# Norm phase: order of the parameter-vector transpose, its evacuation from PSUM and the normalising of the last token tile

A Trainium2 kernel in raw Bass, reviewed for correctness before it was run.

## The reference

~~~python
import jax, jax.numpy as jnp
from jax import lax
import numpy as np
D_MODEL = 1024
BATCH = 1
SEQ = 512
DEPTH = 1
CHUNK = 64
Q_BLOCK = 128
N_BRANCH = 3
ATTN_HEADS = 8
ATTN_HEAD_DIM = 64
ATTN_WIDTH = ATTN_HEADS * ATTN_HEAD_DIM
POOL_WINDOWS = (2, 4, 8, 16)
POOL_GROUPS = 4
POOL_WIDTH = 512
POOL_GROUP_DIM = POOL_WIDTH // POOL_GROUPS
CONV_WIDTH = 512
CONV_K = 3
FFN_HIDDEN = -(-(8 * D_MODEL) // (3 * 256)) * 256
RMS_EPS = 1e-6
NEG_INF = -1e30
IN_SPLITS = (ATTN_WIDTH, ATTN_WIDTH, ATTN_WIDTH, ATTN_HEADS, POOL_WIDTH,
             CONV_WIDTH, CONV_WIDTH, CONV_WIDTH, N_BRANCH * D_MODEL)
IN_COLS = sum(IN_SPLITS)
IN_SPLIT_POINTS = tuple(int(p) for p in np.cumsum(IN_SPLITS)[:-1])
kernel_name = "hybrid_fox_pool_shortconv_gated_block"
def rms_norm(x, g):
    xf = x.astype(jnp.float32)
    y = xf * lax.rsqrt(jnp.mean(xf * xf, axis=-1, keepdims=True) + RMS_EPS)
    return (y * g.astype(jnp.float32)).astype(x.dtype)
def forgetting_attention(q, k, v, f_logit, b_f):
    B, S, H, Dh = q.shape
    log_f = jax.nn.log_sigmoid((f_logit + b_f).astype(jnp.float32))
    F = jnp.cumsum(log_f, axis=1)
    F_k = F.transpose(0, 2, 1)
    nblk = S // Q_BLOCK
    q_blocks = q.reshape(B, nblk, Q_BLOCK, H, Dh).swapaxes(0, 1)
    F_q_blocks = F.reshape(B, nblk, Q_BLOCK, H).swapaxes(0, 1)
    q_pos_blocks = jnp.arange(S, dtype=jnp.int32).reshape(nblk, Q_BLOCK)
    k_pos = jnp.arange(S, dtype=jnp.int32)
    scale = Dh ** -0.5
    def one_block(args):
        q_i, F_q_i, pos_i = args
        logits = jnp.einsum('bqhd,bkhd->bhqk', q_i, k).astype(jnp.float32) * scale
        decay = F_q_i.transpose(0, 2, 1)[..., :, None] - F_k[..., None, :]
        mask = k_pos[None, :] <= pos_i[:, None]
        logits = jnp.where(mask, logits + decay, NEG_INF)
        p = jax.nn.softmax(logits, axis=-1)
        return jnp.einsum('bhqk,bkhd->bqhd', p.astype(v.dtype), v)
    out = lax.map(one_block, (q_blocks, F_q_blocks, q_pos_blocks))
    return out.swapaxes(0, 1).reshape(B, S, H * Dh)
def multiscale_pool(u, pool_w, pool_scale):
    B, S, C = u.shape
    uf = u.astype(jnp.float32)
    c0 = jnp.pad(jnp.cumsum(uf, axis=1), ((0, 0), (1, 0), (0, 0)))
    n_avail = jnp.arange(1, S + 1, dtype=jnp.float32)[:, None]
    outs = []
    for g, w in enumerate(POOL_WINDOWS):
        sl = slice(g * POOL_GROUP_DIM, (g + 1) * POOL_GROUP_DIM)
        cg = c0[..., sl]
        lag = jnp.pad(cg, ((0, 0), (w, 0), (0, 0)))[:, :S + 1]
        mean = (cg - lag)[:, 1:] / jnp.minimum(n_avail, float(w))
        outs.append(mean - uf[..., sl])
    d = jnp.stack(outs, axis=2).astype(u.dtype)
    y = jnp.einsum('bsgc,gcd->bsgd', d, pool_w).reshape(B, S, C)
    return y * pool_scale
def short_gated_conv(v, gate_b, gate_c, conv_w):
    C = v.shape[-1]
    z = gate_c * v
    y = lax.conv_general_dilated(z, conv_w[:, None, :], window_strides=(1,),
                                 padding=[(CONV_K - 1, 0)],
                                 dimension_numbers=('NWC', 'WIO', 'NWC'),
                                 feature_group_count=C)
    return gate_b * y
def setup_inputs(seed: int = 0) -> dict:
    key = jax.random.key(seed)
    ks = jax.random.split(key, 18)
    f32 = jnp.float32
    def nrm(k, shape, fan_in):
        return jax.random.normal(k, shape, f32) * (fan_in ** -0.5)
    return {
        "x": jax.random.normal(ks[0], (BATCH, SEQ, D_MODEL), f32),
        "attn_norm": 1.0 + 0.05 * jax.random.normal(ks[1], (DEPTH, D_MODEL), f32),
        "w_in": nrm(ks[2], (DEPTH, D_MODEL, IN_COLS), D_MODEL),
        "b_forget": jax.random.uniform(ks[3], (DEPTH, ATTN_HEADS), f32, 1.0, 4.0),
        "b_gate": 0.1 * jax.random.normal(ks[4], (DEPTH, N_BRANCH * D_MODEL), f32),
        "w_proj_attn": nrm(ks[5], (DEPTH, ATTN_WIDTH, D_MODEL), ATTN_WIDTH),
        "pool_w": nrm(ks[6], (DEPTH, POOL_GROUPS, POOL_GROUP_DIM, POOL_GROUP_DIM), POOL_GROUP_DIM),
        "pool_scale": 1.0 + 0.1 * jax.random.normal(ks[7], (DEPTH, POOL_WIDTH), f32),
        "w_proj_pool": nrm(ks[8], (DEPTH, POOL_WIDTH, D_MODEL), POOL_WIDTH),
        "conv_w": nrm(ks[9], (DEPTH, CONV_K, CONV_WIDTH), CONV_K),
        "w_proj_conv": nrm(ks[10], (DEPTH, CONV_WIDTH, D_MODEL), CONV_WIDTH),
        "w_out": nrm(ks[11], (DEPTH, D_MODEL, D_MODEL), D_MODEL),
        "ffn_norm": 1.0 + 0.05 * jax.random.normal(ks[12], (DEPTH, D_MODEL), f32),
        "w_gate_up": nrm(ks[13], (DEPTH, D_MODEL, 2 * FFN_HIDDEN), D_MODEL),
        "w_down": nrm(ks[14], (DEPTH, FFN_HIDDEN, D_MODEL), FFN_HIDDEN),
        "final_norm": 1.0 + 0.05 * jax.random.normal(ks[15], (D_MODEL,), f32),
    }
def reference(x, attn_norm, w_in, b_forget, b_gate, w_proj_attn, pool_w, pool_scale,
              w_proj_pool, conv_w, w_proj_conv, w_out, ffn_norm, w_gate_up, w_down,
              final_norm):
    B, S, D = x.shape
    for l in range(DEPTH):
        h = rms_norm(x, attn_norm[l])
        proj = h @ w_in[l]
        q, k, v, f_logit, u, cv, cb, cc, g = jnp.split(proj, IN_SPLIT_POINTS, axis=-1)
        heads = (B, S, ATTN_HEADS, ATTN_HEAD_DIM)
        y_a = forgetting_attention(q.reshape(heads), k.reshape(heads), v.reshape(heads),
                                   f_logit, b_forget[l]) @ w_proj_attn[l]
        y_b = multiscale_pool(u, pool_w[l], pool_scale[l]) @ w_proj_pool[l]
        y_c = short_gated_conv(cv, cb, cc, conv_w[l]) @ w_proj_conv[l]
        gates = jax.nn.sigmoid(g + b_gate[l]).reshape(B, S, N_BRANCH, D)
        mixed = gates[..., 0, :] * y_a + gates[..., 1, :] * y_b + gates[..., 2, :] * y_c
        x = x + mixed @ w_out[l]
        h = rms_norm(x, ffn_norm[l])
        a, b = jnp.split(h @ w_gate_up[l], 2, axis=-1)
        x = x + (jax.nn.silu(a) * b) @ w_down[l]
    return rms_norm(x, final_norm)
_drawn_inputs = setup_inputs
def setup_inputs(seed=0):
    import zlib
    import numpy as np
    out = dict(_drawn_inputs(seed))
    spreads = {}
    factors = {}
    for name, (base, spread) in spreads.items():
        noise = np.random.default_rng([zlib.crc32(name.encode()), seed]).standard_normal(out[name].shape)
        drawn = base * np.exp(spread * noise) if base else spread * noise
        out[name] = __import__('jax').numpy.asarray(drawn.astype(out[name].dtype))
    for name, factor in factors.items():
        out[name] = (out[name] * factor).astype(out[name].dtype)
    return out
~~~

## The kernel before

This version passed the check below.

Parts that the change does not touch are left out, as marked.

~~~python
from contextlib import ExitStack
import concourse.bass as bass
from concourse import mybir
ALU = mybir.AluOpType
ACT = mybir.ActivationFunctionType
F32 = mybir.dt.float32
F32R = mybir.dt.float32r
I32 = mybir.dt.int32
AX_X = mybir.AxisListType.X
P = 128
SLOTS = 3
UB = 8
EPS = 1e-6
NEG_INF = -1e30
STAGES = [("norm", 1, 0), ("front", 1, 5), ("pair", 4, 6), ("mix", 1, 6), ("rounds", 1, 90),
          ("out", 1, 8),
          ("ffn_first", 1, 2), ("ffn_head", 1, 6), ("turns", 1, 105),
          ("ffn_last", 1, 6), ("down", 1, 77)]
ROUNDS = [(0, 2)] + [(i, br) for i in range(1, 4) for br in range(3)]
PER_ROUND = 9
PARTS, LOADS = PER_ROUND * len(ROUNDS), 3 * len(ROUNDS)
LATER = ("out", "ffn_first", "ffn_head", "turns")
TURNS = range(4, 19)
PER_TURN = 7
TURN_LOADS = 2 * len(TURNS)
LAST_STAGES = ("ffn_last", "down")
RAISED = {
# ... lines 28 to 73 left out
def hybrid_block(nc, x, attn_norm, w_in, b_forget, b_gate, w_proj_attn, pool_w, pool_scale,
# ... lines 75 to 77 left out
    S, D = x.shape
    H = b_forget.shape[1]
    AW = w_proj_attn.shape[1]
    HD = AW // H
    FH = w_down.shape[1]
    TB, DB, WB, FB = S // P, D // P, AW // P, FH // P
    POOL_WINDOWS = (2, 4, 8, 16)
    PAD = max(POOL_WINDOWS)
    SCALE = float(HD) ** -0.5
# ... lines 87 to 89 left out
    COL_Q, COL_K, COL_V, COL_F = 0, AW, 2 * AW, 3 * AW
    COL_U = COL_F + H
    COL_CV, COL_CB, COL_CC = COL_U + AW, COL_U + 2 * AW, COL_U + 3 * AW
    COL_G = COL_U + 4 * AW
    V_ATTN, V_FFN, V_GATE = 0, DB, 2 * DB
    V_SCALE = V_GATE + 3 * DB
    V_CONV = V_SCALE + WB
    N_VECS = V_CONV + conv_k * WB
    with ExitStack() as ctx:
        def sb(name, shape, dt=F32):
            return ctx.enter_context(nc.sbuf_tensor(name, shape, dt))
        def sem(name):
            return ctx.enter_context(nc.semaphore(name))
# ... lines 103 to 111 left out
        OPERANDS_AT = 16512
        COLS = (DB + FB) * 2 * S + S
# ... lines 114 to 120 left out
        TAIL = 2 * DB * S + 6 * WB * S + 2 * DB * S
# ... lines 122 to 127 left out
        WIDE_AT = 2 * DB * S + 3 * 9 * 2 * P
        wide = nc.alloc_sbuf_tensor_at("wide", [P, DB * S], F32, offset=OPERANDS_AT + 4 * WIDE_AT)
        x2_kept = nc.dram_tensor("x2_kept", [S, D], F32, kind="Internal").ap()
# ... lines 131 to 145 left out
        H_HI, H_LO = opnd(0, DB)
        BR = [opnd(2 * DB * S + 2 * WB * S * b, WB) for b in range(3)]
# ... lines 148 to 150 left out
        VV = [T0 + 8 * S, T0 + 9 * S]
        PT_AT = [0, 4 * P, 7 * P, 9 * P]
        PT_COLS = 11 * P
        PT = [(T0 + 10 * S + 2 * PT_COLS * a, T0 + 10 * S + 2 * PT_COLS * a + PT_COLS)
              for a in range(2)]
        DF = [(PT[0][0] + S * j, PT[0][0] + S * (j + 1)) for j in (0, 2)]
        PW_HI, PW_LO = PT[0][0] + 4 * S, PT[0][0] + 5 * S
        MX_HI, MX_LO = opnd(T0, DB)
        HID = 2 * DB * S
        VECS_AT, WARM = S - P, 20
        POOL_MAP = ((5, 1, 1), (6, 1, 1), (7, 1, 1), (5, 2, 2))
# ... lines 162 to 209 left out
        VT, CV, CB, CY, PV_LO, PV = 0, 1, 2, 3, 4, 5
        HALF = D // 2
        ACC = 4
        PARTS_AT, ROUNDS_AT = stage_of("rounds")[0], stage_of("rounds")[0] % SLOTS
        B11, B21, PRJ_A, T2, T1, T3, B22, PRJ_B, T4 = range(PER_ROUND)
        SUM2, SUM3, SUM4, SUM1 = range(4)
        TRIO = ((0, 1, 2), (4, 5, 6))
        YIELDS = (3, 7)
# ... lines 218 to 229 left out
        PLACES = 8
        FOURTH = 2
        TURNS_AT, TURN_SLOT = stage_of("turns")[0], stage_of("turns")[0] % SLOTS
        F11, F21, F2, F1, F3, F22, F4 = range(PER_TURN)
        TRIO2 = ((4, 5, 6), (7, 0, 1))
        GATES_AT, UPS_AT = (3, 5), (4, 0)
        TILES = {v: TURNS[v - 1] // 2 for v in range(1, len(TURNS)) if TURNS[v - 1] % 2}
        SUMMED = list(TILES.values()) + [0, 1, 9, 10]
# ... lines 238 to 259 left out
        JUNK_OUT, JUNK, FG = 5, 2, 4
# ... lines 261 to 264 left out
        F_LOW, F_CONSTS = 32, 12
        vec_rows = work[0:N_VECS, PAD + 5 * S:PAD + 5 * S + P]
        pw_raw = big_y[:, 0:4 * P]
        L_AT = [0, 3 * P, 6 * P, 9 * P]
        L_COLS = 13 * P
        F_AT = 2 * L_COLS
        f_hi, f_lo = [big_y[r:r + H, F_AT:F_AT + S] for r in (0, F_LOW)]
        RSTD, DIAG = big_y[:, 0:S], big_y[:, S:2 * S]
        TW = 2 * P
        S4_, S2_, S3_, S1_, A11, A21, A12, A22 = 0, 1, 2, 3, 4, 5, 7, 8
        TILE = 9 * TW
        R = FB // 2
        RING = 3 * SLOTS
        NU = stage_of("down")[0]
        U_2, U_3, U_4 = NU + 2 * R, NU + 5 * R, NU + 6 * R
        AB, DB_, FB_, EB = (2, 3), (6, 7), (4, 5), (0, 1)
        N1 = 0
        ROWS4 = [(r,) for r in range(4)] + [(r, r + 1) for r in range(4, R - 1, 2)] + [(R - 1,)]
        LATE, LAST = 5, R - 2
        ROWS3 = [(0,)] + [(r, r + 1) for r in range(1, R, 2)]
        QUARTER = HALF // 2
        PIECES = [[(0, HALF)], [(0, HALF)], [(0, HALF)], [(0, QUARTER), (QUARTER, HALF)]]
        LAST_BANKS = AB
        SS_OUT, SS_DOWN, SS_LAST = 48, 56, 20
        SS_SUM, MINUS_HALF = 26, 60
# ... lines 290 to 295 left out
        banks = [ctx.enter_context(nc.psum_tensor(f"bank{b}", [P, S], F32)) for b in range(8)]
# ... lines 297 to 490 left out
                                 w_down[row * P:(row + 1) * P, c * HALF:(c + 1) * HALF]
                                 ).then_inc(landed[s], 16)
            for r in range(R):
                sp.wait_ge(w_lo, NU - SLOTS + r + 1 if r < SLOTS else NU + 2 * (r - SLOTS) + 2)
                sp.sem_inc(loads_begun, 1)
                load_down(r, [(2 * r, 1), (2 * r, 0)])
            for r in range(R):
                sp.wait_ge(w_lo, U_2 + 3 * (r - SLOTS) + 3 if r >= SLOTS
                           else NU + 2 * (R + r - SLOTS) + 2)
                sp.sem_inc(loads_begun, 1)
                load_down(R + r, [(2 * r, 0), (2 * r + 1, 0)])
            for q, rows in enumerate(ROWS3):
                if q < SLOTS:
                    sp.wait_ge(w_lo, U_2 + 3 * (R + q - SLOTS) + 3)
                else:
                    sp.wait_ge(w_lo, U_3 + ROWS3[q - SLOTS][-1] + 1)
                    sp.wait_ge(summed, 3 * R + ROWS3[q - SLOTS][-1] + 1)
                sp.sem_inc(loads_begun, 1)
                load_down(2 * R + q, [(2 * r + 1, 1) for r in rows])
            sp.wait_ge(used, U_2 + 6)
            sp.dma_start(final_g, final_norm.rearrange("(a d) -> a d", a=1).to_broadcast([P, D])
                         ).then_inc(final_g_in, 16)
            n = 0
            for t in range(TB):
                for lo, hi in PIECES[t]:
                    n += 1
                    for c, scaled in ((0, out_left), (1, out_right)):
                        sp.wait_ge(scaled, n)
                        sp.dma_start(out[t * P:(t + 1) * P, c * HALF + lo:c * HALF + hi],
                                     sent(t, c)[:, lo:hi]).then_inc(stored, 16)
            sp.wait_ge(stored, 16 * 2 * n)
        @block.gpsimd
        def _(pool):
            nc.gpsimd.memset(ident[:], 0.0).then_inc(consts, 1)
            nc.gpsimd.memset(mask[:], 0.0).then_inc(consts, 1)
            nc.gpsimd.memset(ones[:], 1.0).then_inc(consts, 1)
            pool.wait_ge(consts, 3)
            nc.gpsimd.affine_select(out=ident[:], in_=ident[:], compare_op=ALU.not_equal, fill=1.0,
                                    base=0, pattern=[[-1, P]], channel_multiplier=1
                                    ).then_inc(consts, 1)
            nc.gpsimd.iota(steps16[:], pattern=[[1, PAD]], base=1, channel_multiplier=0
                           ).then_inc(consts, 1)
            diag = mask[:, S - P:S]
            nc.gpsimd.affine_select(out=diag, in_=diag, compare_op=ALU.is_ge, fill=NEG_INF,
                                    base=0, pattern=[[-1, P]], channel_multiplier=1
                                    ).then_inc(consts, 1)
            nc.gpsimd.memset(stat[:, MINUS_HALF:MINUS_HALF + 1], -0.5).then_inc(power, 1)
            pool.wait_ge(power, 1)
            def root(t, var, rstd):
                pool.wait_ge(var, t + 1)
                nc.gpsimd.tensor_tensor(stat[:, 12 + t:13 + t], stat[:, 4 + t:5 + t],
                                        stat[:, MINUS_HALF:MINUS_HALF + 1], ALU.pow
                                        ).then_inc(rstd, 1)
            for t in range(TB):
                root(t, x1_var, x1_rstd)
            begun = 0
            for tiles, first, fill in ((Q2, 0, -1.0), (K2, 2, 1.0)):
                for a in range(2):
                    rows = op(tiles[a])
                    nc.gpsimd.memset(rows.bitcast(F32), 0.0).then_inc(f_consts, 1)
                    begun += 1
                    for r in (first, first + 1):
                        pool.wait_ge(f_consts, begun)
                        nc.gpsimd.affine_select(out=rows, in_=rows.bitcast(F32),
                                                compare_op=ALU.not_equal, fill=fill,
                                                base=-((1 - a) * HD + r), pattern=[[0, S]],
                                                channel_multiplier=1).then_inc(f_consts, 1)
                        begun += 1
            assert begun == F_CONSTS
            pool.wait_ge(f_consts, F_CONSTS)
            pool.wait_ge(vector_tile, count("vector_tile", "front", 0, 2))
            for i in range(WB):
                if i > 0:
                    pool.wait_ge(full[6], count("full6", "pair", i - 1, 2))
                for a in range(2):
                    h, at = 2 * i + a, (1 - a) * HD
                    f_pair = big_y[h:h + F_LOW + 1:F_LOW, F_AT:F_AT + S]
                    pool.dma_start(op(Q2[a], S, slice(at + 2, at + 4)).bitcast(F32), f_pair
                                   ).then_inc(f_in, 16)
                    pool.dma_start(op(K2[a], S, slice(at, at + 2)).bitcast(F32), f_pair
                                   ).then_inc(f_in, 16)
            for t in range(TB):
                root(t, x2_var, x2_rstd)
        @block.tensor
        def _(pe):
            def begin(b, stage, i, k):
                before = count(f"free{b}", stage, i, k - 1)
                if not (isinstance(before, int) and before == 0):
                    pe.wait_ge(free[b], before)
            def product(b, s, blocks, hi, lo, first, last, width=S, ready=None):
                for n, (wb, k) in enumerate(blocks):
                    if ready is not None:
                        ready(k)
                    w = slice(wb * P, (wb + 1) * P)
                    a, z = first and n == 0, last and n == len(blocks) - 1
                    nc.tensor.matmul(banks[b][:, 0:width], whi[:, s, w], op(hi + k * S),
                                     start=a, stop=False)
                    nc.tensor.matmul(banks[b][:, 0:width], whi[:, s, w], op(lo + k * S),
                                     start=False, stop=False)
                    mm = nc.tensor.matmul(banks[b][:, 0:width], wlo[:, s, w], op(hi + k * S),
                                          start=False, stop=z)
                return mm
            def unit_ready(stage, i, j):
                n, s = unit(stage, i, j)
                pe.wait_ge(w_lo, n + 1)
                return s
            def whole(b, stage, i, j, k, hi, lo):
                s = unit_ready(stage, i, j)
                begin(b, stage, i, k)
                mm = product(b, s, [(c, c) for c in range(UB)], hi, lo, True, True)
                mm.then_inc(used, 1)
            pe.wait_ge(consts, 4)
            for n in range(WARM):
                nc.tensor.transpose(banks[7][:, VECS_AT:S], ident[:], ident[:])
            for t in range(TB):
                if t == TB - 1:
                    pe.wait_ge(const_in, 16 * 6)
                    nc.tensor.transpose(banks[7][:, VECS_AT:VECS_AT + N_VECS], vec_rows,
                                        ident[0:N_VECS, 0:N_VECS]).then_inc(full[7], 1)
                for k in range(DB):
                    if k % 4 == 0 and (t == TB - 1 or k == 0):
                        pe.wait_ge(vector_tile,
                                   count("vector_tile", "norm", 0, t + 1 + k // 4))
                    if t == TB - 1 and k == 7:
                        begin(7, "norm", 0, 2)
                    tr = nc.tensor.transpose(banks[k][:, t * P:(t + 1) * P],
                                             big_y[:, t * D + k * P:t * D + (k + 1) * P], ident[:])
                    if t == TB - 1:
                        tr.then_inc(full[k], 1)
            def h_ready(k):
                if k == 0:
                    pe.wait_ge(first_lo, 1)
                elif k == 4:
                    pe.wait_ge(w_lo, unit("front", 0, 0)[0] + 1)
                wait_free(pe, k, "norm", 0, 1 if k < 7 else 2)
            def pool_map(g):
                pe.wait_ge(op_lo, count("op_lo", "front", 0, g + 1))
                if g == 0:
                    pe.wait_ge(pool_w_lo, 1)
                b, use, _ = POOL_MAP[g]
                begin(b, "front", 0, use)
                w = slice(g * P, (g + 1) * P)
                dh, dl = DF[g % 2]
                nc.tensor.matmul(banks[b][:], op(PW_HI)[:, w], op(dh), start=True, stop=False)
                nc.tensor.matmul(banks[b][:], op(PW_HI)[:, w], op(dl), start=False, stop=False)
                nc.tensor.matmul(banks[b][:], op(PW_LO)[:, w], op(dh), start=False, stop=True
                                 ).then_inc(full[b], 1)
            begin(0, "front", 0, 1)
            product(0, unit("front", 0, 0)[1], [(c, c) for c in range(UB)], H_HI, H_LO, True, True,
                    ready=h_ready).then_inc(used, 1)
            whole(1, "front", 0, 1, 1, H_HI, H_LO)
            whole(2, "front", 0, 2, 1, H_HI, H_LO)
            pool_map(0)
            whole(3, "front", 0, 3, 1, H_HI, H_LO)
            pool_map(1)
            s = unit_ready("front", 0, 4)
            begin(4, "front", 0, 1)
            for k in range(DB):
                w = whi[:, s, k * P:(k + 1) * P]
                nc.tensor.matmul(banks[4][:], w, op(H_HI + k * S), start=(k == 0), stop=False)
                mm = nc.tensor.matmul(banks[4][:], w, op(H_LO + k * S), start=False,
                                      stop=(k == DB - 1))
            mm.then_inc(used, 1)
            pool_map(2)
            pool_map(3)
            with pe.Fori(0, WB) as i:
                whole(0, "pair", i, 0, 1, H_HI, H_LO)
                whole(1, "pair", i, 1, 1, H_HI, H_LO)
                s = unit_ready("pair", i, 2)
                begin(2, "pair", i, 1)
                product(2, s, [(c, c) for c in range(6)], H_HI, H_LO, True, False)
                wait_free(pe, 0, "pair", i, 1)
                wait_free(pe, 1, "pair", i, 1)
                pe.wait_ge(op_hi, count("op_hi", "pair", i, 3))
                pe.wait_ge(f_in, i * 64 + 64)
                for a in range(2):
                    if a == 1:
                        product(2, s, [(6, 6)], H_HI, H_LO, False, False)
                    for b in range(TB):
                        begin(3 + b, "pair", i, a + 1)
                        n = max(b + 1, 2) * P
                        dst = banks[3 + b][:, 0:n]
                        nc.tensor.matmul(dst, op(QS[a] + b * P, P), op(KK[a], n),
                                         start=True, stop=False)
                        nc.tensor.matmul(dst, op(Q2[a] + b * P, P), op(K2[a], n),
                                         start=False, stop=True).then_inc(full[3 + b], 1)
                product(2, s, [(7, 7)], H_HI, H_LO, False, True
                        ).then_inc(used, 1)
                whole(0, "pair", i, 3, 2, H_HI, H_LO)
                wait_free(pe, 2, "pair", i, 1)
                begin(7, "pair", i, 1)
                for t in range(TB):
                    tr = nc.tensor.transpose(banks[7][:, t * P:(t + 1) * P],
                                             wk(VT)[:, t * P:(t + 1) * P], ident[:])
                tr.then_inc(full[7], 1)
                whole(1, "pair", i, 4, 2, H_HI, H_LO)
                def turn_probs(a):
                    pe.wait_ge(probs, count("probs", "pair", i, a + 1))
                    for j in range(TB):
                        begin(3 + j, "pair", i, 3 + a)
                        for b in range(j, TB):
                            at = a * L_COLS + L_AT[b] + j * P
                            tr = nc.tensor.transpose(banks[3 + j][:, b * P:(b + 1) * P],
                                                     big_y[:, at:at + P], ident[:])
                        tr.then_inc(full[3 + j], 1)
                turn_probs(0)
                s = unit_ready("pair", i, 5)
                begin(2, "pair", i, 2)
                product(2, s, [(c, c) for c in range(6)], H_HI, H_LO, True, False)
                turn_probs(1)
                product(2, s, [(c, c) for c in range(6, 8)], H_HI, H_LO, False, True
                        ).then_inc(used, 1)
                for a, b, k in ((0, 7, 2), (1, 3, 5)):
                    wait_free(pe, 7, "pair", i, 1)
                    for j in range(TB):
                        wait_free(pe, 3 + j, "pair", i, 3 + a)
                    begin(b, "pair", i, k)
                    for j in range(TB):
                        first = min(j, TB - 2)
                        dst = banks[b][:, first * P:S]
                        n, at = S - first * P, PT_AT[j]
                        vj = slice(j * P, (j + 1) * P)
                        nc.tensor.matmul(dst, op(VV[a])[:, vj], op(PT[a][0] + at, n),
                                         start=(j == 0), stop=False)
                        mm = nc.tensor.matmul(dst, op(VV[a])[:, vj], op(PT[a][1] + at, n),
                                              start=False, stop=(j == TB - 1))
                    mm.then_inc(full[b], 1)
            def project(j, parts):
                s = unit_ready("mix", 0, j)
                for half, (br, b, k) in enumerate(parts):
                    begin(b, "mix", 0, k)
# ... lines 722 to 731 left out
            TOK = S // 2
# ... lines 733 to 874 left out
            IN_PAIRS = (0, 4, 1, 5, 2, 6, 3, 7)
# ... lines 876 to 993 left out
        def _(act):
# ... lines 995 to 1146 left out
            TOK = S // 2
# ... lines 1148 to 1394 left out
                    second_hi(r - 3)
            for r in range(R):
                u, s = U_2 + 3 * r, (R + r) % SLOTS
                act.wait_ge(summed, R + 2 * r + 1)
                parts_hi(u, raw[:, s, 0:2 * HALF], 2)
                act.wait_ge(summed, R + 2 * r + 2)
                parts_hi(u + 2, chain(r))
                if r < 3:
                    second_hi(R - 3 + r)
                if r >= 3:
                    third_hi(r - 3)
            def left_square(t, adds):
                act.wait_ge(added, adds)
                act.wait_ge(scalar_tile, count("scalar_tile", "down", 0, t))
                tile(wk(JUNK), tok(big_x, t, 0), ACT.Square,
                     accum_out=stat[:, SS_DOWN + t:SS_DOWN + t + 1])
            for q, rows in enumerate(ROWS3):
                s, want = landed_down(2 * R + q)
                act.wait_ge(landed[s], want)
                for at, n in in_one(U_3 + rows[0], len(rows)):
                    parts_hi(U_3 + rows[at], raw[:, s, at * HALF:(at + n) * HALF], n)
                if q < 3:
                    third_hi(R - 3 + q)
            for rows in ROWS4:
                act.wait_ge(summed, 3 * R + rows[-1] + 1)
                for at, n in in_one(U_4 + rows[0], len(rows)):
                    parts_hi(U_4 + rows[at], chain(rows[at], n), n)
                if rows[0] == 6:
                    left_square(0, 9)
                    left_square(1, 10)
            left_square(2, 11)
            left_square(3, 12)
            act.wait_ge(scalar_tile, count("scalar_tile", "down", 0, 4))
            def right_square(t):
                act.wait_ge(x2_done, t + 1)
                if t > 0:
                    act.wait_ge(x2_square, t)
                lo, hi = PIECES[t][0]
                nc.scalar.activation(wk(JUNK, hi - lo), tok(big_x, t, 1)[:, lo:hi], ACT.Square,
                                     accum_out=stat[:, SS_LAST + t:SS_LAST + t + 1]
                                     ).then_inc(x2_square, 1)
            def left_out(t):
                act.wait_ge(x2_rstd, t + 1)
                for lo, hi in PIECES[t]:
                    nc.scalar.activation(sent(t, 0)[:, lo:hi], tok(big_x, t, 0)[:, lo:hi],
                                         ACT.Copy, scale=stat[:, 12 + t:13 + t]
                                         ).then_inc(out_left, 1)
            right_square(0)
            right_square(1)
            left_out(0)
            left_out(1)
            right_square(2)
            left_out(2)
            right_square(3)
            left_out(3)
        @block.vector
        def _(dve):
            where = {}
            def enter(stage, i=0):
                if where:
                    leave()
                where.update(stage=stage, i=i, steps=0)
            def leave():
                want = RAISED["vector_step"].get(where["stage"], 0)
                assert where["steps"] == want, (where, want)
            def step(ins):
                where["steps"] += 1
                ins.then_inc(vector_step, 1)
                dve.wait_ge(vector_step, count("vector_step", where["stage"], where["i"],
                                               where["steps"]))
            def split_lo(stage, i, j):
                n, s = unit(stage, i, j)
                dve.wait_ge(w_hi, n + 1)
                nc.vector.tensor_tensor(wlo[:, s, :], raw[:, s, :], whi[:, s, :].bitcast(F32),
                                        ALU.subtract).then_inc(w_lo, 1)
            def operand_lo(stage, i, k, hi, lo, src, scale=None, bank=None):
                dve.wait_ge(op_hi, count("op_hi", stage, i, k))
                if scale is None:
                    ins = nc.vector.tensor_tensor(lo, src, hi.bitcast(F32), ALU.subtract)
                else:
                    ins = nc.vector.scalar_tensor_tensor(out=lo, in0=src, scalar=scale,
                                                         in1=hi.bitcast(F32), op0=ALU.mult,
                                                         op1=ALU.subtract)
                ins.then_inc(op_lo if bank is None else free[bank], 1)
            def newton(rstd, var, tmp, out):
                step(nc.vector.tensor_tensor(tmp, var, rstd, ALU.mult))
                step(nc.vector.tensor_tensor(tmp, tmp, rstd, ALU.mult))
                step(nc.vector.tensor_scalar(tmp, tmp, -0.5, 1.5, ALU.mult, ALU.add))
                return nc.vector.tensor_tensor(out, tmp, rstd, ALU.mult)
            enter("norm")
            dve.wait_ge(consts, 5)
            step(nc.vector.tensor_copy(recip16[:], steps16[:]))
            step(nc.vector.reciprocal(recip16[:], recip16[:]))
            for g, w in enumerate(POOL_WINDOWS):
                step(nc.vector.tensor_scalar(inv16[:, g, :], recip16[:], 1.0 / w, None, ALU.max))
            step(nc.vector.memset(cum[:, 0:PAD], 0.0))
            def mean_square(t):
                dve.wait_ge(scalar_tile, count("scalar_tile", "norm", 0, t + 1))
                nc.vector.tensor_scalar(stat[:, 4 + t:5 + t], stat[:, t:t + 1], 1.0 / D, EPS,
                                        ALU.mult, ALU.add).then_inc(x1_var, 1)
            def normed(t, lo, hi):
                dve.wait_ge(x1_rstd, t + 1)
                nc.vector.tensor_scalar(big_y[:, t * D + lo:t * D + hi],
                                        big_x[:, t * D + lo:t * D + hi],
                                        stat[:, 12 + t:13 + t], None, ALU.mult
                                        ).then_inc(vector_tile, 1)
            def first_low(lo, hi, ready, done):
                dve.wait_ge(*ready)
                nc.vector.tensor_tensor(wlo[:, 0, lo:hi], raw[:, 0, lo:hi],
                                        whi[:, 0, lo:hi].bitcast(F32), ALU.subtract
                                        ).then_inc(done, 1)
            for t in range(TB - 1):
                mean_square(t)
                normed(t, 0, D)
            mean_square(TB - 1)
            wait_full(dve, 7, "norm", 0, 1)
            nc.vector.tensor_copy(vecs[:], banks[7][:, VECS_AT:VECS_AT + N_VECS]
                                  ).then_inc(free[7], 1)
            wait_free(dve, 7, "norm", 0, 1)
            normed(TB - 1, 0, HALF)
            normed(TB - 1, HALF, D)
            first_low(0, HALF, (first_hi, 1), first_lo)
            for k in range(DB):
                operand_lo("norm", 0, k + 1, op(H_HI + k * S), op(H_LO + k * S), banks[k][:],
                           vecs[:, V_ATTN + k:V_ATTN + k + 1], k)
                if k == 2:
                    first_low(HALF, D, (w_hi, unit("front", 0, 0)[0] + 1), w_lo)
            split_lo("front", 0, 1)
            split_lo("front", 0, 2)
            enter("front")
            def pool_diff(g):
                w, bank = POOL_WINDOWS[g], g
                if g > 0:
                    dve.wait_ge(op_lo, count("op_lo", "front", 0, g))
                wait_unit(dve, "front", 0, g)
                step(nc.vector.tensor_tensor_scan(cum[:, PAD:], ones[:], banks[bank][:], 0.0,
                                                  ALU.mult, ALU.add))
                step(nc.vector.tensor_tensor(diff, cum[:, PAD:], cum[:, PAD - w:PAD + S - w],
                                             ALU.subtract))
                step(nc.vector.tensor_tensor(edge[:], diff[:, 0:PAD], inv16[:, g, :], ALU.mult))
                step(nc.vector.scalar_tensor_tensor(out=diff, in0=diff, scalar=1.0 / w,
                                                    in1=banks[bank][:], op0=ALU.mult,
                                                    op1=ALU.subtract))
                nc.vector.tensor_tensor(diff[:, 0:PAD], edge[:], banks[bank][:, 0:PAD],
                                        ALU.subtract).then_inc(free[bank], 1)
            def diff_lo(g, k):
                operand_lo("front", 0, k, op(DF[g % 2][0]), op(DF[g % 2][1]), diff)
            def pool_lo(g, k):
                b = POOL_MAP[g][0]
                operand_lo("front", 0, k, op(BR[1][0] + g * S), op(BR[1][1] + g * S), banks[b][:],
                           vecs[:, V_SCALE + g:V_SCALE + g + 1], b)
            pool_diff(0)
            diff_lo(0, 1)
            dve.wait_ge(pool_w_hi, 1)
            nc.vector.tensor_tensor(op(PW_LO), pw_raw, op(PW_HI).bitcast(F32), ALU.subtract
                                    ).then_inc(pool_w_lo, 1)
            split_lo("front", 0, 3)
            pool_diff(1)
            n, s = unit("front", 0, 4)
            dve.wait_ge(w_hi, n + 1)
            blocks = [w[:, s, :].rearrange("p (k c) -> p k c", c=P) for w in (whi, raw)]
            nc.vector.tensor_tensor(blocks[0][:, :, F_LOW:F_LOW + H], blocks[1][:, :, 0:H],
                                    blocks[0][:, :, 0:H].bitcast(F32), ALU.subtract
                                    ).then_inc(w_lo, 1)
            diff_lo(1, 2)
            pool_diff(2)
            split_lo("front", 0, 5)
            pool_lo(0, 3)
            diff_lo(2, 4)
            pool_diff(3)
            pool_lo(1, 5)
            diff_lo(3, 6)
            dve.wait_ge(scalar_tile, count("scalar_tile", "front", 0, 1))
            nc.vector.scalar_tensor_tensor(out=fz, in0=banks[4][0:H, :], scalar=bias_f[:, 0:1],
                                           in1=fe, op0=ALU.add, op1=ALU.add).then_inc(free[4], 1)
            wait_free(dve, 4, "front", 0, 1)
            nc.vector.scalar_tensor_tensor(out=fe, in0=fz, scalar=-1.0, in1=fz, op0=ALU.mult,
                                           op1=ALU.max).then_inc(vector_tile, 1)
            split_lo("front", 0, 6)
            pool_lo(2, 7)
            split_lo("front", 0, 7)
            dve.wait_ge(scalar_tile, count("scalar_tile", "front", 0, 3))
            step(nc.vector.scalar_tensor_tensor(out=fz, in0=fz, scalar=0.0, in1=fe, op0=ALU.min,
                                                op1=ALU.subtract))
            step(nc.vector.tensor_tensor_scan(fe, ones[0:H, :], fz, 0.0, ALU.mult, ALU.add))
            step(nc.vector.tensor_copy(f_hi.bitcast(F32R), fe))
            nc.vector.tensor_tensor(f_lo.bitcast(F32R), fe, f_hi, ALU.subtract
                                    ).then_inc(vector_tile, 1)
            pool_lo(3, 8)
            dve.wait_ge(f_consts, F_CONSTS)
            for a in range(2):
                for half in PT[a]:
                    zeros = op(half + PT_AT[TB - 1], P).bitcast(F32)
                    step(nc.vector.memset(zeros, 0.0))
            with dve.Fori(0, WB) as i:
                enter("pair", i)
                dve.wait_ge(op_hi, count("op_hi", "pair", i, 1))
                for a in range(2):
                    rows = half_rows(a)
                    ins = nc.vector.scalar_tensor_tensor(
                        out=op(QS[a], S, half_rows(1 - a)), in0=banks[0][rows, :], scalar=SCALE,
                        in1=op(QS[a], S, rows).bitcast(F32), op0=ALU.mult, op1=ALU.subtract)
                ins.then_inc(free[0], 1)
                split_lo("pair", i, 3)
                dve.wait_ge(op_hi, count("op_hi", "pair", i, 2))
                for a in range(2):
                    rows = half_rows(a)
                    ins = nc.vector.tensor_tensor(op(K2[a], S, rows), banks[1][rows, :],
                                                  op(KK[a], S, rows).bitcast(F32), ALU.subtract)
                ins.then_inc(free[1], 1)
                split_lo("pair", i, 4)
                for a in range(2):
                    lg = big_y[:, a * L_COLS:(a + 1) * L_COLS]
                    for b in range(TB):
                        n = (b + 1) * P
                        wait_full(dve, 3 + b, "pair", i, a + 1)
                        nc.vector.tensor_tensor(lg[:, L_AT[b]:L_AT[b] + n], banks[3 + b][:, 0:n],
                                                mask[:, S - n:S], ALU.add).then_inc(free[3 + b], 1)
                    for b in range(TB):
                        wait_free(dve, 3 + b, "pair", i, a + 1)
                    for b in range(TB):
                        step(nc.vector.tensor_reduce(
                            stat[:, 32 + 4 * a + b:33 + 4 * a + b],
                            lg[:, L_AT[b]:L_AT[b] + (b + 1) * P], AX_X, ALU.max))
                    nc.vector.tensor_scalar(stat[:, 16 + 4 * a:20 + 4 * a],
                                            stat[:, 32 + 4 * a:36 + 4 * a], -1.0, None, ALU.mult
                                            ).then_inc(row_max, 1)
                for a in range(2):
                    dve.wait_ge(exp_done, count("exp_done", "pair", i, a + 1))
                    step(nc.vector.reciprocal(stat[:, 40 + 4 * a:44 + 4 * a],
                                              stat[:, 24 + 4 * a:28 + 4 * a]))
                    for b in range(TB):
                        at = a * L_COLS + L_AT[b]
                        lg = big_y[:, at:at + (b + 1) * P]
                        ins = nc.vector.tensor_scalar(lg, lg, stat[:, 40 + 4 * a + b:41 + 4 * a + b],
                                                      None, ALU.mult)
# ... lines 1631 to 1674 left out
            TOK = S // 2
# ... lines 1676 to 2272 left out
_INS = ["x", "attn_norm", "w_in", "b_forget", "b_gate", "w_proj_attn", "pool_w", "pool_scale",
        "w_proj_pool", "conv_w", "w_proj_conv", "w_out", "ffn_norm", "w_gate_up", "w_down",
        "final_norm"]
def kernel(**inputs):
# ... lines 2277 to 2282 left out
    for name in _INS:
        a = _np.ascontiguousarray(inputs[name])
        arrays[f"in_{name}_dram"] = a
        args.append(nc.dram_tensor(f"in_{name}_dram", a.shape, _mybir.dt.from_np(a.dtype),
                                   kind="ExternalInput").ap())
    shape = inputs["x"].shape
    args.append(nc.dram_tensor("out_0_dram", shape, F32, kind="ExternalOutput").ap())
# ... lines 2290 to 2293 left out
~~~

## The change

The per-channel vectors (norm weights, gate biases, pool scale, conv taps) are turned by the tensor engine through spare columns of bank 7 and copied to `vecs`. The change issues that transpose one token tile earlier, so it is ready before the last tile arrives. The vector engine then normalises the first half of the last tile before it copies `vecs`, and normalises the second half while the copy completes. The aim is to let the last tile's transposes start sooner.

~~~diff
--- before.py
+++ after.py
@@ -602,9 +602,9 @@
             pe.wait_ge(consts, 4)
             for n in range(WARM):
                 nc.tensor.transpose(banks[7][:, VECS_AT:S], ident[:], ident[:])
             for t in range(TB):
-                if t == TB - 1:
+                if t == TB - 2:
                     pe.wait_ge(const_in, 16 * 6)
                     nc.tensor.transpose(banks[7][:, VECS_AT:VECS_AT + N_VECS], vec_rows,
                                         ident[0:N_VECS, 0:N_VECS]).then_inc(full[7], 1)
                 for k in range(DB):
@@ -1506,14 +1506,14 @@
             for t in range(TB - 1):
                 mean_square(t)
                 normed(t, 0, D)
             mean_square(TB - 1)
+            normed(TB - 1, 0, HALF)
             wait_full(dve, 7, "norm", 0, 1)
             nc.vector.tensor_copy(vecs[:], banks[7][:, VECS_AT:VECS_AT + N_VECS]
                                   ).then_inc(free[7], 1)
+            normed(TB - 1, HALF, D)
             wait_free(dve, 7, "norm", 0, 1)
-            normed(TB - 1, 0, HALF)
-            normed(TB - 1, HALF, D)
             first_low(0, HALF, (first_hi, 1), first_lo)
             for k in range(DB):
                 operand_lo("norm", 0, k + 1, op(H_HI + k * S), op(H_LO + k * S), banks[k][:],
                            vecs[:, V_ATTN + k:V_ATTN + k + 1], k)
~~~

## The check

The check is the build for the chip, then a run in the instruction-level simulator with its race detector on. The run must end, and the outputs must be finite and agree with the reference within bounds. The ways it can end:

A. it passes
B. a data race: two accesses to the same memory (SBUF, PSUM or DRAM) that nothing orders, a PSUM bank conflict among them
C. a semaphore race: a wait that different increments can meet, or an increment or clear that is not ordered with a wait and can change what the wait sees
D. deadlock or hang: instructions wait on each other for ever, whether the build finds the cycle, the simulator stops, or the run times out
E. NaN or inf turns up in an output or on the way
F. wrong values: finite, but they differ from the reference by more than the check allows
G. a read of memory that was never written or still holds another tile's data, or an access out of bounds
H. the build refuses the kernel: no space, an operand or instruction that the hardware rules do not allow, or a check of the builder such as low-precision accumulation
I. the chip stops the program with an error

## The review, before the run

**Bank 7, vector columns against token columns (highest risk).** `VECS_AT = S - P = 384` and `N_VECS = 16 + 24 + 4 + 12 = 56`, so the vectors occupy columns 384:440 of bank 7. Token tile t writes columns 128t to 128t+128 of bank k, so k = 7 at t = 2 writes columns 256:384 of bank 7.

Before the change, the vector transpose followed every t = 0..2 write to bank 7 in PE order. The next write there, t = 3 k = 7, sat behind `begin(7, "norm", 0, 2)`. Bank 7 was therefore quiet from the `full[7]` increment until the copy raised `free[7]`.

After the change, `full[7]` rises at the start of t = 2, ahead of that tile's eight transposes. The last of them writes bank 7. The guard still reads `if t == TB - 1 and k == 7`, so it does not cover t = 2.

Possible orderings between that write and the DVE `tensor_copy(vecs[:], banks[7][...])`:
- PE before DVE: the copy waits only for `full[7] >= 1`, raised before the write. The earlier DVE waits are `scalar_tile` from ScalarE, `consts` and `x1_rstd` from GpSimd, and DVE's own `vector_step`. The code shown does not make any of them depend on that transpose.
- DVE before PE: t = 2 waits for `vector_tile` 3, raised by `normed(2, 0, D)`, which precedes the copy. It does not wait for `free[7]`.

A PE write and a VectorE read of one bank, on the same partitions, are unordered. The columns are disjoint, but the Trainium skill's PSUM page says a collision goes by bank and 32-partition quadrant, not by address.

Overlap in time is plausible. After `normed(2)`, PE runs eight transposes while DVE does `mean_square(3)` and half a `normed`. If the constants land late, both engines are released by the vector transpose almost together.

**`vecs` against its ScalarE reader.** The old order put the copy and `wait_free(dve, 7, "norm", 0, 1)` before both halves of `normed(TB - 1, ...)`. `vector_tile` 4, and so `full[0]` to `full[3]`, implied that `vecs` was written. Now `vector_tile` 4 precedes the copy, and 5 is issued without waiting for it to finish. If ScalarE scales its high parts by `vecs` after only `full[k]`, that read is newly unordered for k = 0 to 3. The ScalarE norm code is not shown, so this stays a second suspicion. It would also be a data race.

**DVE reader of `vecs`.** `wait_free(dve, 7, ...)` still precedes every `operand_lo`. Safe.

**Counts.** `vector_tile` still rises 3 + 1 + 1 = 5 times, and PE waits for 1, 2, 3, 4 and 5. `full[7]` still rises once for the vectors and once at t = 3 k = 7. `free[7]` use 1 is still the copy. No `step` moved, so the builder's step asserts hold.

**Deadlock.** The vector transpose needs `const_in >= 96` and, ahead of it in PE order, `consts` and `vector_tile` 1 and 2, all raised without `full[7]`. DVE raises `vector_tile` 4 before waiting for `full[7]`, which does not need it. PE at t = 3 k = 4 needs 5, which follows the copy. At k = 7 it needs `free[7]`, raised by the copy. No cycle is visible.

**WAR on columns 384:440.** t = 3 k = 7 overwrites them behind `begin(7, "norm", 0, 2)`. The warm-up transposes precede the vector transpose in PE order. Safe.

**`vec_rows`.** It is read earlier than before, behind the same wait for all six constant loads. Safe.

**Values.** A later transpose may clear the bank's written-bits, but not the vector columns' data. The old kernel already read earlier tiles' columns after later transposes into the same bank. Arithmetic is unchanged.

**Least trusted place.** The t = 2, k = 7 transpose into bank 7, which has no wait against the copy of `vecs`. A pass would need a detector that looks only at bytes, or never sees the two overlap, and a ScalarE that is ordered after the copy of `vecs`.

A 0.23, B 0.67, C 0.02, D 0.02, E 0.01, F 0.02, G 0.02, H 0.005, I 0.005.

Forecast: B.

## The result

The version failed with a data race.

~~~text
PsumBankConflict: PSUM bank conflict (core 0): DVE READ(bank7) and the earlier PE WRITE(bank7) both use PSUM bank 7, partitions 0-31, and nothing orders them: the earlier instruction is PE instruction #45 and engine DVE is only synchronized with PE instructions through #37. Two engines may not access one 2048-byte PSUM bank within the same 32-partition quadrant at the same time, reads included and whether or not their bytes overlap (here partitions 0-127 on PE and 0-127 on DVE): the bank is one single-ported RAM per partition and the hardware does not arbitrate. On trn2 the NEFF runs to completion and NRT reports TRAINIUM_NC_ERROR_TYPE_PSUM_COLLISION (NRT_EXEC_COMPLETED_WITH_ERR, code 1004), a colliding read can return corrupted data and a colliding Activation or DVE write is mostly dropped; measured for every pairing of a PE write, an Activation read or write and a DVE read or write in one block, clean across quadrants and across banks. Order the two with a semaphore wait, or put them on different banks. (neuron-cc's scheduler fences such pairs, in a pass concourse does not run; Tile serializes the accesses to each PSUM bank.)
Prior Instruction I-873 :  PE Matmult out=[dt.float32@bank7_set+256:[[512, 128], [1, 128]]] in=[dt.float32@ident_set:[[128, 128], [1, 128]], dt.float32@big_y_set+2944:[[4096, 128], [1, 128]]] start_tensor_calc=True stop_tensor_calc=True is_transpose=True tile_size=(128, 128) tile_position=(0, 0) 
Current Instruction I-6972 : DVE TensorCopy wait:S[full7]>=1 out=[dt.float32@vecs_set:[[56, 128], [1, 56]]] in=[dt.float32@bank7_set+384:[[512, 128], [1, 56]]]  update:S[free7]++1
~~~

## The repair

A later version passed the same check. Against the failing version:

~~~diff
--- before.py
+++ after.py
@@ -596,33 +596,36 @@
                 return s
             def whole(b, stage, i, j, k, hi, lo):
                 s = unit_ready(stage, i, j)
                 begin(b, stage, i, k)
                 mm = product(b, s, [(c, c) for c in range(UB)], hi, lo, True, True)
                 mm.then_inc(used, 1)
             pe.wait_ge(consts, 4)
             for n in range(WARM):
                 nc.tensor.transpose(banks[7][:, VECS_AT:S], ident[:], ident[:])
+            def turn(t, k):
+                tr = nc.tensor.transpose(banks[k][:, t * P:(t + 1) * P],
+                                         big_y[:, t * D + k * P:t * D + (k + 1) * P], ident[:])
+                if t == TB - 1:
+                    tr.then_inc(full[k], 1)
             for t in range(TB):
                 if t == TB - 2:
                     pe.wait_ge(const_in, 16 * 6)
                     nc.tensor.transpose(banks[7][:, VECS_AT:VECS_AT + N_VECS], vec_rows,
                                         ident[0:N_VECS, 0:N_VECS]).then_inc(full[7], 1)
-                for k in range(DB):
-                    if k % 4 == 0 and (t == TB - 1 or k == 0):
-                        pe.wait_ge(vector_tile,
-                                   count("vector_tile", "norm", 0, t + 1 + k // 4))
-                    if t == TB - 1 and k == 7:
-                        begin(7, "norm", 0, 2)
-                    tr = nc.tensor.transpose(banks[k][:, t * P:(t + 1) * P],
-                                             big_y[:, t * D + k * P:t * D + (k + 1) * P], ident[:])
-                    if t == TB - 1:
-                        tr.then_inc(full[k], 1)
+                pe.wait_ge(vector_tile, count("vector_tile", "norm", 0, t + 1))
+                for k in range(DB if t < TB - 2 else DB - 1 if t == TB - 2 else DB // 2):
+                    turn(t, k)
+            begin(7, "norm", 0, 2)
+            turn(TB - 2, 7)
+            pe.wait_ge(vector_tile, count("vector_tile", "norm", 0, TB + 1))
+            for k in range(DB // 2, DB):
+                turn(TB - 1, k)
             def h_ready(k):
                 if k == 0:
                     pe.wait_ge(first_lo, 1)
                 elif k == 4:
                     pe.wait_ge(w_lo, unit("front", 0, 0)[0] + 1)
                 wait_free(pe, k, "norm", 0, 1 if k < 7 else 2)
             def pool_map(g):
                 pe.wait_ge(op_lo, count("op_lo", "front", 0, g + 1))
                 if g == 0:
~~~

## Which parts matter

Each of these was run through the same check:

- only the part of the repair at lines 605 to 605 (from `for t in range(TB):`) of the failing version: failed with a data race, as before

## Why

**The fault.** The line `if t == TB - 2:` moves the transpose of `vec_rows`, with its `.then_inc(full[7], 1)`, from the start of tile t = 3 to the start of tile t = 2. The guard that protects bank 7 did not move with it. It still reads `if t == TB - 1 and k == 7:` followed by `begin(7, "norm", 0, 2)`, so the t = 2, k = 7 transpose writes bank 7 with no wait on `free[7]`.

**How the message follows.** The vector engine's copy reads `banks[7][:, VECS_AT:VECS_AT + N_VECS]` after `wait_full(dve, 7, "norm", 0, 1)`, which the tool prints as `wait:S[full7]>=1`. The count of transposes on the tensor engine, from one, is:

- 20 warm-up transposes (`WARM`).
- 16 transposes for t = 0 and t = 1, which makes 36.
- The vector transpose, which is number 37 and raises `full[7]`.
- Eight transposes for t = 2, numbers 38 to 45.

These are the two numbers in the message: DVE is "only synchronized with PE instructions through #37" and the conflicting write is "#45". The operands agree. `big_y_set+2944` is 2·1024 + 7·128, so t = 2 and k = 7, and `bank7_set+256` is column 2·128.

Nothing orders the pair the other way either. For t = 2 the tensor engine waits for `vector_tile` 3, which `normed(2, 0, D)` raises before the copy. In the older version every bank 7 write of t = 0 to 2 came before the vector transpose in PE order, and the only later one in this phase was behind `begin`.

The columns do not overlap: 256 to 383 are written and 384 to 439 are read. The bank and the partitions are the same, which is what the tool objects to.

**What the repair does.** It holds back the t = 2, k = 7 transpose. The loop bound `DB if t < TB - 2 else DB - 1 if t == TB - 2 else DB // 2` stops t = 2 at k = 6 and t = 3 at k = 3. Then `begin(7, "norm", 0, 2)` waits for the copy's `free[7]`, and only then come `turn(TB - 2, 7)` and, later, the t = 3 transposes for k = 4 to 7. Both bank 7 writes that follow the vector transpose in this phase are now behind the copy. This is a real ordering through a semaphore, so it cures the fault and does not merely silence the check.

The waits for `vector_tile` 4 and 5 keep their values in the new layout. The helper `turn` only packages the transpose. The run with that insertion alone failed with the same kind of race, so the reordered loop and the moved `begin` are what count, with the helper there for them to call.

The vector engine's lines are untouched by the repair, so moving `normed(TB - 1, 0, HALF)` ahead of the copy is not the cause.

A smaller edit would change the guard to `t == TB - 2 and k == 7` (not run). It would hold all of tile 3's transposes back until the copy, which the repair avoids for k = 0 to 3.

**Not settled.** Any use of `vecs` by ScalarE is in lines left out. The repaired version keeps the vector engine's new order and passes, so the check found no race there, but what orders that reader is not visible.

## On a chip

Yes, if the two accesses meet in time: the Trainium skill's page "PSUM — Partial Sum Buffer" reports that a tensor-engine write beside a VectorE read of one bank and quadrant, even at disjoint columns, raises `PSUM_COLLISION` (status 1004) and mostly gives the reader wrong data. Here the reader fills `vecs`, so the norm weights, gate biases and conv taps could be corrupted. How often the two would overlap on a chip is not shown by any run above.

## The review in hindsight

The review was right in letter and cause. The deciding step was to list every write to bank 7 after the new place of `full[7]` and to notice: "The guard still reads `if t == TB - 1 and k == 7`, so it does not cover t = 2." It then tried both orders, PE first and DVE first, and found no wait for either. It also judged by bank and partitions, not by columns, which is where a reader could have stopped at "The columns are disjoint".

It left open whether the detector needs the accesses to overlap in time. The message does not say whether they overlapped in this run. The ground it gives is order: it reports that "nothing orders them" and names the last instruction that DVE is synchronized with.

The second suspicion, ScalarE reading `vecs` after only `full[k]`, was marked as resting on code not shown. The repaired version passed with the vector engine's order unchanged and with the last tile's transposes for k = 0 to 3 still not waiting for the copy, so the check found no fault there.

## What to carry to other kernels

When an instruction that signals a PSUM bank's reader is moved earlier in a loop, list every later write to that bank up to the reader's release, and check that each one waits for the release. A guard written for one trip, such as `t == TB - 1`, has to be checked again when the producer of the data it protects moves. Disjoint columns give no safety: two engines on one bank and one 32-partition quadrant need a semaphore between them.
